# A change to a kernel

A Trainium2 kernel in Tile. Each change is traced through the code before it is run; then its result is given, and at the end why.

## The inputs

From the reference program:

~~~python
D_MODEL = 1024
BATCH = 1
SEQ = 512
DEPTH = 2
N_META = 16
CHUNK = 64
PAD = CHUNK - N_META
D_FF = 2816
EPS = 1e-6
N_MIXERS = 2
N_RET = (DEPTH + 1) // 2
N_GLA = DEPTH // 2
RET_HEADS = 4
RET_DK = D_MODEL // RET_HEADS
RET_DV = 2 * D_MODEL // RET_HEADS
RET_IN = 2 * D_MODEL + 4 * D_MODEL
ROPE_BASE = 10000.0
GLA_HEADS = 4
GLA_DK = D_MODEL // 2 // GLA_HEADS
GLA_DV = D_MODEL // GLA_HEADS
GLA_RANK = 16
GLA_TAU = 16.0
GLA_HK = GLA_HEADS * GLA_DK
GLA_HV = GLA_HEADS * GLA_DV
GLA_IN = 2 * GLA_HK + 2 * GLA_HV + GLA_RANK
kernel_name = "hybrid_retnet_gla_macaron_meta"
_drawn_inputs = setup_inputs
def setup_inputs(seed: int = 0) -> dict:
    key = jax.random.key(seed)
    ks = jax.random.split(key, 20)
    nrm = lambda k, shape, fan_in: jax.random.normal(k, shape, jnp.float32) * (fan_in ** -0.5)
    gain = lambda k, shape: 1.0 + 0.01 * jax.random.normal(k, shape, jnp.float32)
    return {
        "x": jax.random.normal(ks[0], (BATCH, SEQ, D_MODEL), jnp.float32),
        "meta_tokens": jax.random.normal(ks[1], (N_META, D_MODEL), jnp.float32),
        "norm_ffn1": gain(ks[2], (DEPTH, D_MODEL)),
        "ffn1_w_in": nrm(ks[3], (DEPTH, D_MODEL, 2 * D_FF), D_MODEL),
        "ffn1_w_out": nrm(ks[4], (DEPTH, D_FF, D_MODEL), D_FF),
        "norm_mix": gain(ks[5], (DEPTH, D_MODEL)),
        "norm_ffn2": gain(ks[6], (DEPTH, D_MODEL)),
        "ffn2_w_in": nrm(ks[7], (DEPTH, D_MODEL, 2 * D_FF), D_MODEL),
        "ffn2_w_out": nrm(ks[8], (DEPTH, D_FF, D_MODEL), D_FF),
        "ret_w_in": nrm(ks[9], (N_RET, D_MODEL, RET_IN), D_MODEL),
        "ret_head_norm": gain(ks[10], (N_RET, RET_HEADS, RET_DV)),
        "ret_w_out": nrm(ks[11], (N_RET, RET_HEADS * RET_DV, D_MODEL), RET_HEADS * RET_DV),
        "gla_w_in": nrm(ks[12], (N_GLA, D_MODEL, GLA_IN), D_MODEL),
        "gla_w_gate": nrm(ks[13], (N_GLA, GLA_RANK, GLA_HK), GLA_RANK),
        "gla_b_gate": 0.1 * jax.random.normal(ks[14], (N_GLA, GLA_HK), jnp.float32),
        "gla_head_norm": gain(ks[15], (N_GLA, GLA_HEADS, GLA_DV)),
        "gla_w_out": nrm(ks[16], (N_GLA, GLA_HV, D_MODEL), GLA_HV),
        "final_norm": gain(ks[17], (D_MODEL,)),
    }
def setup_inputs(seed=0):
    import zlib
    import numpy as np
    out = dict(_drawn_inputs(seed))
    spreads = {}
    factors = {'norm_ffn1': 6.463,
     'norm_mix': 3.266,
     'norm_ffn2': 26.076,
     'ret_head_norm': 31.301,
     'gla_b_gate': 3.061,
     'gla_head_norm': 64.0,
     'final_norm': 32.907}
    for name, (base, spread) in spreads.items():
        noise = np.random.default_rng([zlib.crc32(name.encode()), seed]).standard_normal(out[name].shape)
        drawn = base * np.exp(spread * noise) if base else spread * noise
        out[name] = __import__('jax').numpy.asarray(drawn.astype(out[name].dtype))
    for name, factor in factors.items():
        out[name] = (out[name] * factor).astype(out[name].dtype)
    return out
~~~

## The kernel

This version passes the check below. Parts that the changes do not touch are left out, as marked.

~~~python
import collections
from contextlib import ExitStack
import numpy as np
import concourse.bass as bass
import concourse.tile as tile
from concourse import mybir
from concourse._compat import with_exitstack
F32 = mybir.dt.float32
F32R = mybir.dt.float32r
I32 = mybir.dt.int32
AF = mybir.ActivationFunctionType
ALU = mybir.AluOpType
P = 128
D = 1024
KD = D // P
NM = 16
T = 528
EPS = 1e-6
NF = 22
GROUPS = ((0, 4), (4, 6), (6, 10), (10, 14), (14, 18), (18, 22))
HALVES = ((0, 264), (264, 528))
GHALVES = ((0, 272), (272, 528))
XHALVES = ((16, 272), (272, 528))
RH, RDV = 4, 512
JT = 112
JW = (112, 112, 112, 112, 80)
CUT = 112
BY_JT = ((0, 112, 4, 448), (448, 80, 1, 80))
BY_P = ((16, 128, 4, 512), (0, 128, 1, 16))
CW = 1024
PW = 512
AHEAD = 5
G_F1, G_MIX, G_F2, G_FIN, G_RH, G_GH, G_BG = 0, 16, 32, 48, 56, 72, 80
NG = 84
class Weights:
    UNIT = ("a11", "s2", "s1", "s3", "a12", "s4", "a22")
    def __init__(self, tc, ctx, raw_bufs=4, bufs=7):
        self.nc = tc.nc
        self.raw_pool = ctx.enter_context(tc.tile_pool(name="wraw", bufs=raw_bufs))
        self.pool = ctx.enter_context(tc.tile_pool(name="wsplit", bufs=bufs))
        self.raw_bufs, self.bufs = raw_bufs, bufs
        self.chunks, self.raw = [], {}
        self.plan, self.parts, self.sums = [], {}, {}
        self.loaded = self.done = self.split = self.taken = 0
        self.live = set()
        self.sum_pool = None
    def add(self, key, ap):
        n = ap.shape[1]
        c = len(self.chunks)
        self.chunks.append(ap)
        for o in range(0, n, PW):
            self.plan.append((key, c, o, min(PW, n - o), o + PW >= n))
    def add_unit(self, key, ap1, ap2, between):
        c = len(self.chunks)
        self.chunks += [ap1, ap2]
        for q in self.UNIT:
            if q == "s3":
                between()
            self.plan.append((key + (q,), c, q, PW, {"s4": c, "a22": c + 1}.get(q)))
    def _load(self):
        while self.loaded < min(self.done + self.raw_bufs, len(self.chunks)):
            ap = self.chunks[self.loaded]
            t = self.raw_pool.tile([P, CW], F32, tag="raw", name=f"raw{self.loaded}")
            self.nc.sync.dma_start(t[:, :ap.shape[1]], ap)
            self.raw[self.loaded] = t
            self.loaded += 1
    def _piece(self, c, q):
        V = self.nc.vector
# ... lines 69 to 73 left out
        if (c, q) not in self.sums:
# ... lines 75 to 77 left out
            t = self.sum_pool.tile([P, PW], F32, tag="wsum", name=f"w{q}_{c}")
# ... lines 79 to 81 left out
    def _split(self, upto):
        oldest = min(self.live, default=self.taken)
        upto = min(upto, len(self.plan), oldest + self.bufs)
        while self.split < upto:
# ... lines 86 to 89 left out
            hi = self.pool.tile([P, PW], F32R, tag="hi", name=f"whi{i}")
            lo = self.pool.tile([P, PW], F32R, tag="lo", name=f"wlo{i}")
# ... lines 92 to 99 left out
    def prime(self, n=None):
        bufs = self.raw_bufs
        self.raw_bufs = n or bufs
        self._load()
        self.raw_bufs = bufs
    def get(self, key):
        i = self.taken
        assert self.plan[i][0] == key, (self.plan[i][0], key)
        n = 1
        while len(key) == len(self.plan[i][0]) and i + n < len(self.plan) and self.plan[i + n][0] == key:
            n += 1
        self.taken += n
        self.live.update(range(i, i + n))
        self._split(i + n)
        return [(j,) + self.parts.pop(j) for j in range(i, i + n)]
    @staticmethod
    def at(w, c):
        _, hi, lo = w[c // PW]
        c %= PW
        return hi[:, c:c + P], lo[:, c:c + P]
    def fetch(self, ahead=AHEAD):
        self._split(self.taken + ahead)
    def free(self, w):
        self.live.difference_update(j for j, _, _ in w)
@with_exitstack
def trunk(ctx, tc, a):
    nc = tc.nc
    V, S, G = nc.vector, nc.scalar, nc.gpsimd
    const = ctx.enter_context(tc.tile_pool(name="const", bufs=1))
    resid = ctx.enter_context(tc.tile_pool(name="resid", bufs=1))
    upool = ctx.enter_context(tc.tile_pool(name="upool", bufs=1))
    tmp = ctx.enter_context(tc.tile_pool(name="tmp", bufs=2))
    acc = ctx.enter_context(tc.tile_pool(name="acc", bufs=4, space=bass.MemoryType.PSUM))
    W = Weights(tc, ctx)
    def plan_ffn(w_in, w_out, layer, which):
        def out(gi, ds):
            f0, f1 = GROUPS[gi]
            for d in ds:
                W.add((which, layer, "o", gi, d), w_out[layer, d, :, f0 * P:f1 * P])
        for gi, (f0, f1) in enumerate(GROUPS):
            if gi == 0:
                for f in range(f0, f1):
                    W.add((which, layer, "g", f), w_in[layer, f])
                    W.add((which, layer, "u", f), w_in[layer, NF + f])
                continue
            ds = list(range(KD))
            per = KD // (f1 - f0)
            for f in range(f0, f1, 2):
                for s, o in (("g", 0), ("u", NF)):
                    mine, ds = ds[:per], ds[per:]
                    W.add_unit((which, layer, s, f), w_in[layer, o + f], w_in[layer, o + f + 1],
                               lambda: out(gi - 1, mine[:per // 2]))
                    out(gi - 1, mine[per // 2:])
        out(len(GROUPS) - 1, range(KD))
    def plan_ro(h):
        for dp in range(4):
            W.add(("ro", h, dp), a["ret_o"][h, dp])
# ... lines 157 to 195 left out
    xa = resid.tile([P, KD, T], F32, name="xa")
    x = [xa[:, d, :] for d in range(KD)]
    xT = a["xT"].rearrange("(d p) t -> p d t", p=P)
    gains = const.tile([P, NG], F32, name="gains")
# ... lines 200 to 205 left out
    ident = const.tile([P, P], F32, name="ident")
    nc.sync.dma_start(ident, a["tri"][0])
    causal = const.tile([P, P], F32, name="causal")
    nc.sync.dma_start(causal, a["tri"][1])
    ones = const.tile([P, P], F32, name="ones")
    V.memset(ones, 1.0)
    half_neg = const.tile([P, 8], F32, name="half_neg")
    V.memset(half_neg, -0.5)
    uh = [upool.tile([P, T], F32R, tag=f"uh{d}", name=f"uh{d}") for d in range(KD)]
    ul = [upool.tile([P, T], F32R, tag=f"ul{d}", name=f"ul{d}") for d in range(KD)]
    rb = upool.tile([P, T], F32, tag="rb", name="rb")
    rc = upool.tile([P, 8], F32, tag="rc", name="rc")
    pend = collections.deque()
    def later(n, fn):
        pend.append([n, fn])
    def hook():
        W.fetch()
        if pend:
            pend[0][0] -= 1
            if pend[0][0] <= 0:
                pend.popleft()[1]()
    def drain_pending():
        while pend:
            pend.popleft()[1]()
    def mm3(ps, lh, ll, rh, rl, start, stop, **kw):
        nc.tensor.matmul(ps, lhsT=lh, rhs=rh, start=start, stop=False, **kw)
        nc.tensor.matmul(ps, lhsT=lh, rhs=rl, start=False, stop=False, **kw)
        nc.tensor.matmul(ps, lhsT=ll, rhs=rh, start=False, stop=stop, **kw)
    def acc_tile(name):
        return acc.tile([P, 2, 512], F32, tag="acc", name=name)
    def proj(ps_out, w, off, nk, xh, xl, rng):
        for k in range(nk):
            mm3(ps_out, *W.at(w, off + k * P),
                xh[k][:, rng[0]:rng[1]], xl[k][:, rng[0]:rng[1]], k == 0, k == nk - 1)
    def split(hi, lo, src):
        S.copy(hi, src)
        V.tensor_sub(lo, src, hi.bitcast(F32))
    def rsqrt_rows(sq, n, width, name, finish):
        w = 88 if n == 264 else 128
        nj = n // w
        st = acc_tile(f"st_{name}")[:, 0, :]
        for j in range(nj):
            nc.tensor.matmul(st[:w, j:j + 1], lhsT=sq[:, j * w:(j + 1) * w], rhs=ones[:, 0:1],
                             start=(j == 0), stop=(j == nj - 1), skip_group_check=True)
        ms = tmp.tile([P, 4], F32, tag="ms", name=f"ms_{name}")
        V.tensor_scalar(ms[:w, :nj], st[:w, :nj], 1.0 / width, EPS, ALU.mult, ALU.add)
        r = tmp.tile([P, 4], F32, tag="r", name=f"r_{name}")
        G.tensor_tensor(r[:w, :nj], ms[:w, :nj], half_neg[:w, :nj], ALU.pow)
        dg = tmp.tile([P, 512], F32, tag="dg", name=f"dg_{name}", bufs=1)
        V.tensor_tensor(dg[:w, :n].rearrange("p (j t) -> p j t", j=nj),
                        ident[:w, :w].unsqueeze(1).broadcast_to([w, nj, w]),
                        r[:w, :nj].unsqueeze(2).broadcast_to([w, nj, w]), ALU.mult)
        def spread():
            bc = acc_tile(f"bc_{name}")[:, 0, :]
            nc.tensor.matmul(bc[:, :n], lhsT=ones[:w, :], rhs=dg[:w, :n], start=True, stop=True)
            finish(bc)
        return spread
    count = [0]
    def enter(gcol, by):
        count[0] += 1
        name = f"n{count[0]}"
        t0 = min(b[0] for b in by)
        sq = tmp.tile([P, T], F32, tag="sqa", name=f"sqa_{name}", bufs=1)
        def scaled(d):
            g = gains[:, gcol + d:gcol + d + 1]
            split_scaled(uh[d][:, t0:], ul[d][:, t0:], x[d][:, t0:], g)
        def squared(d):
            if d == 0:
                S.activation(sq[:, t0:], x[0][:, t0:], AF.Square)
            else:
                t = tmp.tile([P, T], F32, tag="sg", name=f"sq_{name}_{d}")
                S.activation(t[:, t0:], x[d][:, t0:], AF.Square)
                V.tensor_add(sq[:, t0:], sq[:, t0:], t[:, t0:])
            if d == KD - 1:
                later(1, stats)
        def feed(d):
            scaled(d)
            if d >= 2:
                squared(d - 2)
            if d == KD - 1:
                squared(d - 1)
                squared(d)
        def stats():
            st = acc_tile(f"st_{name}")[:, 0, :]
            col, first = 0, True
            cols = []
            for b0, w, nb, _ in by:
                for j in range(nb):
                    nc.tensor.matmul(st[:w, col + j:col + j + 1], lhsT=sq[:, b0 + j * w:b0 + (j + 1) * w],
                                     rhs=ones[:, 0:1], start=first, stop=b0 == by[-1][0] and j == nb - 1,
                                     skip_group_check=True)
                    first = False
                cols.append(col)
                col += nb
            dg = tmp.tile([P, T], F32, tag="dg", name=f"dg_{name}", bufs=1)
            for (b0, w, nb, m), c in zip(by, cols):
                ms = tmp.tile([P, 4], F32, tag="ms", name=f"ms_{name}{c}")
                V.tensor_scalar(ms[:w, :nb], st[:w, c:c + nb], 1.0 / D, EPS, ALU.mult, ALU.add)
                r = rc[:w, c:c + nb]
                G.tensor_tensor(r, ms[:w, :nb], half_neg[:w, :nb], ALU.pow)
                n = m // nb
                V.tensor_tensor(dg[:w, b0:b0 + m].rearrange("p (j t) -> p j t", j=nb),
                                ident[:w, :n].unsqueeze(1).broadcast_to([w, nb, n]),
                                r.unsqueeze(2).broadcast_to([w, nb, n]), ALU.mult)
            def spread():
                for b0, w, nb, m in by:
                    bc = acc_tile(f"bc_{name}_{b0}")[:, 0, :]
                    nc.tensor.matmul(bc[:, :m], lhsT=ones[:w, :], rhs=dg[:w, b0:b0 + m], start=True, stop=True)
                    S.copy(rb[:, b0:b0 + m], bc[:, :m])
            later(2, spread)
        feed.scaled, feed.squared, feed.gcol = scaled, squared, gcol
        return feed
    def split_scaled(hi, lo, src, by_row):
        S.activation(hi, src, AF.Copy, scale=by_row)
        V.scalar_tensor_tensor(lo, src, by_row, hi.bitcast(F32), ALU.mult, ALU.subtract)
    def pair(t, halves):
        return t[:, halves[0][0]:halves[1][1]].rearrange("p (b t) -> p b t", b=2)
    def width(halves):
        return halves[0][1] - halves[0][0]
    def ffn(which, layer, halves, gcol, feed):
        me = f"{which}{layer}"
        (a0, a1), (b0, b1) = halves
        wd = a1 - a0
        with tc.tile_pool(name=f"h_{me}", bufs=10) as hp, tc.tile_pool(name=f"t_{me}", bufs=1) as tp, \
                tc.tile_pool(name=f"s_{me}", bufs=4) as sp:
            W.sum_pool = sp
            th = [tp.tile([P, 4, 264], F32R, tag=f"th{k}", name=f"th{me}{k}") for k in range(4)]
            tl = [tp.tile([P, 4, 264], F32R, tag=f"tl{k}", name=f"tl{me}{k}") for k in range(4)]
            def hidden(f, hh, hl, up):
                hh.append(hp.tile([P, T], F32R, tag="hh", name=f"hh{me}{f}"))
                hl.append(hp.tile([P, T], F32R, tag="hl", name=f"hl{me}{f}"))
                split(hh[-1][:, a0:], hl[-1][:, a0:], up[:, a0:])
            def tiles(s, f):
                return tmp.tile([P, T], F32, tag={"g": "sg", "u": "hf"}[s], name=f"{s}{me}{f}")
            def normed(k, r0, r1):
                t = tmp.tile([P, T], F32, tag=("sqa", "dg")[k // 4], name=f"un{me}{k}_{r0}", bufs=1)
                V.scalar_tensor_tensor(t[:, r0:r1], x[k][:, r0:r1], gains[:, gcol + k:gcol + k + 1], rb[:, r0:r1],
                                       ALU.mult, ALU.mult)
                return t
            def sums(k):
                u1, u2 = normed(k, a0, b1), normed(k + 4, a0, b1)
                t = tp.tile([P, 4, 264], F32, tag="tt", name=f"tt{me}{k}")
                V.tensor_sub(t[:, 0, :wd], u1[:, b0:b1], u1[:, a0:a1])
                V.tensor_sub(t[:, 1, :wd], u2[:, b0:b1], t[:, 0, :wd])
                V.tensor_sub(t[:, 2, :wd], u2[:, b0:b1], u1[:, b0:b1])
                V.tensor_sub(t[:, 3, :wd], u2[:, a0:a1], t[:, 1, :wd])
                split(th[k][:, :, :wd], tl[k][:, :, :wd], t[:, :, :wd])
            def renorm(k, r0, r1):
                t = normed(k, r0, r1)
                split(uh[k][:, r0:r1], ul[k][:, r0:r1], t[:, r0:r1])
            def unit(s, f, first, mid, done):
                xy, zz = acc_tile(f"xy{me}{s}{f}"), acc_tile(f"z{me}{s}{f}")
                ps = {"X": xy[:, 0, :wd], "Y": xy[:, 1, :wd], "Z": zz[:, 0, :wd]}
                su = tp.tile([P, 4, 264], F32, tag="su", name=f"su{me}{s}{f}")
                s1, s5, u2, u3 = (su[:, i, :wd] for i in range(4))
                started = set()
                def quarter(q, into, what):
                    w = W.get((which, layer, s, f, q))
                    for k in range(4):
                        if what[0] == "t":
                            i = int(what[1]) - 1
                            rh, rl = th[k][:, i, :wd], tl[k][:, i, :wd]
                        else:
                            kk = k + 4 * (int(what[1]) - 1)
                            r0, r1 = halves[int(what[2]) - 1]
                            rh, rl = uh[kk][:, r0:r1], ul[kk][:, r0:r1]
                        mm3(ps[into], *W.at(w, k * P), rh, rl, k == 0 and into not in started, k == 3, skip_group_check=True)
                    started.add(into)
                    W.free(w)
                    hook()
                quarter("a11", "X", "b11")
                S.copy(s1, ps["X"])
                quarter("s2", "Y", "t2")
                V.tensor_add(u2, ps["Y"], s1)
                quarter("s1", "Z", "t1")
                S.copy(s5, ps["Z"])
                mid()
                quarter("s3", "Y", "t3")
                V.tensor_add(u3, ps["Y"], s1)
                quarter("a12", "X", "b21")
                done(0, 0, None, ps["X"])
                quarter("s4", "Z", "b22")
                done(0, 1, ps["Z"], u2)
                done(1, 1, u3, s5)
                quarter("a22", "Y", "t4")
                done(1, 0, ps["Y"], s1)
            prev = None
            for gi, (f0, f1) in enumerate(GROUPS):
                hh, hl = [], []
                for f in range(f0, f1 if gi == 0 else f0):
                    ps = {}
                    for s in "gu":
                        w = W.get((which, layer, s, f))
                        ps[s] = acc_tile(f"p{me}{s}{f}")
                        for hf, (r0, r1) in enumerate(halves):
                            proj(ps[s][:, hf, :wd], w, 0, KD, uh, ul, (r0, r1))
                            if hf == 1:
                                W.free(w)
                            hook()
                    if f == 0:
                        drain_pending()
                    sg, up = tiles("g", f), tiles("u", f)
                    V.tensor_mul(pair(sg, halves), ps["g"][:, :, :wd], pair(rb, halves))
                    S.activation(sg[:, a0:], sg[:, a0:], AF.Silu)
                    V.tensor_mul(pair(up, halves), ps["u"][:, :, :wd], pair(rb, halves))
                    V.tensor_mul(up[:, a0:], up[:, a0:], sg[:, a0:])
                    hidden(f, hh, hl, up)
                    sums(f)
                if gi == 0:
                    for k in range(KD):
                        renorm(k, a0, a1)
                    for k in range(4, KD):
                        renorm(k, b0, b1)
                todo = prev or []
                per = KD // (f1 - f0)
                for f in range(f0, f0 if gi == 0 else f1, 2):
                    sg, up = [], []
                    for s in "gu":
                        res = [tiles(s, f + i) for i in range(2)]
                        mine, todo = todo[:per], todo[per:]
                        def done(i, hf, a_, b_):
                            o = res[i][:, halves[hf][0]:halves[hf][1]]
                            if s == "g":
                                if a_ is None:
                                    S.activation(o, b_, AF.Silu)
                                else:
                                    V.tensor_add(o, a_, b_)
                                    S.activation(o, o, AF.Silu)
                            else:
                                g = sg[i][:, halves[hf][0]:halves[hf][1]]
                                if a_ is None:
                                    V.tensor_mul(o, b_, g)
                                else:
                                    V.tensor_add(o, a_, b_)
                                    V.tensor_mul(o, o, g)
                        unit(s, f, gi == 1 and f == f0 and s == "g", lambda: [st() for st in mine[:per // 2]], done)
                        for st in mine[per // 2:]:
                            st()
# ... lines 444 to 453 left out
                else:
                    out_last(key, hh, hl, halves, 0.5)
    def out_steps(name, key, hh, hl, halves, scale, feed, per=1):
        nk, wd = len(hh), width(halves)
        ws = {}
# ... lines 459 to 473 left out
    def out_proj(*args, **kw):
        for st in out_steps(*args, **kw):
            st()
    def out_last(key, hh, hl, halves, scale):
        nk, wd = len(hh), width(halves)
        tail = 4
        sqa = [upool.tile([P, T], F32, tag=f"ul{hf}", name=f"sqf{hf}") for hf in range(2)]
        ws, ps, xg = {}, {}, {}
        out_a = a["out"].rearrange("(d p) t -> p d t", p=P)
        def evac(d, hf):
            r0, r1 = halves[hf]
            V.scalar_tensor_tensor(x[d][:, r0:r1], ps[d][:, hf, :wd], scale, x[d][:, r0:r1], ALU.mult, ALU.add)
            if d == 0:
                S.activation(sqa[hf][:, :wd], x[0][:, r0:r1], AF.Square)
            else:
                t = tmp.tile([P, T], F32, tag="hf", name=f"sqf{hf}_{d}")
                S.activation(t[:, :wd], x[d][:, r0:r1], AF.Square)
                V.tensor_add(sqa[hf][:, :wd], sqa[hf][:, :wd], t[:, :wd])
            if hf == 1:
                xg[d] = upool.tile([P, wd], F32, tag=f"uh{d}", name=f"xg{d}")
                S.activation(xg[d], x[d][:, r0:r1], AF.Copy, scale=gains[:, G_FIN + d:G_FIN + d + 1])
        def first_half(bc):
            r0, r1 = halves[0]
            for q in range(4):
                y = upool.tile([P, T], F32, tag=f"ul{2 + q}", name=f"y{q}")[:, :2 * wd]
                for i in range(2):
                    d = 2 * q + i
                    V.scalar_tensor_tensor(y[:, i * wd:(i + 1) * wd], x[d][:, r0:r1], gains[:, G_FIN + d:G_FIN + d + 1], bc[:, :wd],
                                           ALU.mult, ALU.mult)
                nc.sync.dma_start(out_a[:, 2 * q:2 * q + 2, :], y.rearrange("p (b t) -> p b t", b=2))
        for d in range(KD):
            ws[d] = W.get(key(d))
            ps[d] = acc_tile(f"pl_{d}")
            for hf, (r0, r1) in enumerate(halves[:1 if d >= KD - tail else 2]):
                proj(ps[d][:, hf, :wd], ws[d], 0, nk, hh, hl, (r0, r1))
                if hf == 1:
                    W.free(ws[d])
                hook()
            for hf in range(1 if d >= KD - tail else 2):
                evac(d, hf)
        later(1, lambda: later(1, rsqrt_rows(sqa[0], wd, D, "fa", first_half)))
        for d in range(KD - tail, KD):
            ps[d] = acc_tile(f"pl2_{d}")
            r0, r1 = halves[1]
            proj(ps[d][:, 1, :wd], ws[d], 0, nk, hh, hl, (r0, r1))
            W.free(ws[d])
            hook()
            evac(d, 1)
        drain_pending()
        drain_pending()
        yt = [acc_tile(f"yt{j}") for j in range(2)]
        def turn(d):
            for j in range(2):
                nc.tensor.transpose(yt[j][:, d // 4, (d % 4) * P:(d % 4 + 1) * P], xg[d][:, j * P:(j + 1) * P], ident)
        for d in range(KD - 2):
            turn(d)
        st = acc_tile("st_fb")[:, 0, :]
        for j in range(2):
            nc.tensor.matmul(st[:, j:j + 1], lhsT=sqa[1][:, j * P:(j + 1) * P], rhs=ones[:, 0:1],
                             start=(j == 0), stop=(j == 1), skip_group_check=True)
        for d in range(KD - 2, KD):
            turn(d)
        ms = tmp.tile([P, 4], F32, tag="ms", name="ms_fb")
        V.tensor_scalar(ms[:, :2], st[:, :2], 1.0 / D, EPS, ALU.mult, ALU.add)
        r = tmp.tile([P, 4], F32, tag="r", name="r_fb")
        G.tensor_tensor(r[:, :2], ms[:, :2], half_neg[:, :2], ALU.pow)
        for b in range(2):
            for j in range(2):
                ys = (tmp.tile([P, T], F32, tag="hf", name=f"yb{j}{b}") if j else
                      upool.tile([P, T], F32, tag=f"ul{6 + b}", name=f"yb{j}{b}"))[:, :512]
                if j == 0:
                    S.activation(ys, yt[j][:, b, :], AF.Copy, scale=r[:, j:j + 1])
                else:
                    V.tensor_scalar(ys, yt[j][:, b, :], r[:, j:j + 1], None, ALU.mult)
                nc.sync.dma_start(a["out_b"][j * P:(j + 1) * P, b * 512:(b + 1) * 512], ys)
    def retention(feed):
        with tc.tile_pool(name="retp", bufs=1) as rp:
            og = {}
            def out(h, fd=None):
                out_proj(f"r{h}", lambda dp: ("ro", h, dp), og[h][0], og[h][1], HALVES, 1.0, fd, per=2)
            for h in range(RH):
                tabs, qk = {}, {}
                for i, s in enumerate("qk"):
                    tabs[s] = rp.tile([P, 2, T], F32, tag="rope" + s, name=f"rope{s}{h}")
                    nc.sync.dma_start(tabs[s], a["rope"][h, i])
                def rope(s):
                    ps = []
                    for m in range(2):
                        w = W.get(("rqk", (0 if s == "q" else 8) + 2 * h + m))
                        ps.append(acc_tile(f"p{s}{h}{m}"))
                        for hf, r in enumerate(HALVES):
                            proj(ps[m][:, hf, :264], w, 0, KD, uh, ul, r)
                            if hf == 1:
                                W.free(w)
                            hook()
                    if h == 0 and s == "q":
                        drain_pending()
                    tab = tabs[s]
                    for c in range(2):
                        V.tensor_mul(tab[:, c, :], tab[:, c, :], rb)
                    for m, (ca, cb, op) in enumerate(((0, 1, ALU.subtract), (1, 0, ALU.add))):
                        pa = tmp.tile([P, T], F32, tag="sg", name=f"ra{s}{h}{m}")
                        pb = tmp.tile([P, T], F32, tag="hf", name=f"rb{s}{h}{m}")
                        V.tensor_mul(pair(pa, HALVES), ps[0][:, :, :264], pair(tab[:, ca, :], HALVES))
                        V.tensor_mul(pair(pb, HALVES), ps[1][:, :, :264], pair(tab[:, cb, :], HALVES))
                        V.tensor_tensor(pa, pa, pb, op)
                        qk[s, m] = [rp.tile([P, T], F32R, tag=f"{s}{i}{m}", name=f"{s}{i}{m}_{h}") for i in range(2)]
# ... lines 581 to 586 left out
                for m in range(4):
                    w = W.get(("rv", h, m))
                    pv = acc_tile(f"pv{h}{m}")
                    for hf, r in enumerate(HALVES):
                        proj(pv[:, hf, :264], w, 0, KD, uh, ul, r)
                        if hf == 1:
                            W.free(w)
                        hook()
                    vt.append(rp.tile([P, T], F32, tag=f"gs{m}", name=f"vt{h}{m}"))
                    S.copy(pair(vt[m], HALVES), pv[:, :, :264])
                vh = rp.tile([P, 5, RDV], F32R, tag="vh", name=f"vh{h}")
                vl = rp.tile([P, 5, RDV], F32R, tag="vl", name=f"vl{h}")
                def turn(j):
                    j0, jw = j * JT, JW[j]
                    tv = acc_tile(f"tv{h}{j}")[:, 0, :]
                    for m in range(4):
                        nc.tensor.transpose(tv[:jw, m * P:(m + 1) * P], vt[m][:, j0:j0 + jw], ident)
                    split_scaled(vh[:jw, j, :], vl[:jw, j, :], tv[:jw, :], rc[:jw, j:j + 1])
                ph, pl, sgs = [], [], []
                def score(j):
                    j0, jw = j * JT, JW[j]
                    sc = acc_tile(f"sc{h}{j}")
                    ph.append(rp.tile([P, T - j0], F32R, tag=f"ph{j}", name=f"ph{h}{j}"))
                    pl.append(rp.tile([P, T - j0], F32R, tag=f"pl{j}", name=f"pl{h}{j}"))
                    segs = HALVES if j == 0 else ((j0, T),)
                    n = segs[0][1] - segs[0][0]
                    for b, (i0, i1) in enumerate(segs):
# ... lines 614 to 622 left out
                def gate(m):
                    w = W.get(("rg", h, m))
                    pg = acc_tile(f"pg{h}{m}")
                    sg = rp.tile([P, T], F32, tag=f"gs{m}", name=f"gs{h}{m}")
                    for hf, r in enumerate(HALVES):
                        proj(pg[:, hf, :264], w, 0, KD, uh, ul, r)
                        if hf == 1:
                            W.free(w)
                        hook()
                    V.tensor_mul(pair(sg, HALVES), pg[:, :, :264], pair(rb, HALVES))
                    S.activation(sg, sg, AF.Silu)
                    sgs.append(sg)
# ... lines 635 to 639 left out
                sqs = tmp.tile([P, T], F32, tag="sqa", name=f"osq{h}", bufs=1)
                for m in range(4):
# ... lines 642 to 654 left out
                    t = sqs if m == 0 else tmp.tile([P, T], F32, tag="sg", name=f"osq{h}{m}")
# ... lines 656 to 665 left out
                og[h] = [[rp.tile([P, T], F32R, tag=tags[i][m], name=f"og{i}{h}{m}") for m in range(4)]
                         for i in range(2)]
                def finish(q0, q1, h=h, sgs=sgs):
                    def fin(bc):
                        for m in range(4):
                            t = tmp.tile([P, T], F32, tag="hf", name=f"og{h}{m}{q0}")[:, :q1 - q0]
                            V.tensor_mul(t, sgs[m][:, q0:q1], bc[:, :q1 - q0])
                            split(og[h][0][m][:, q0:q1], og[h][1][m][:, q0:q1], t)
                    return fin
                def stats(sqs=sqs, h=h, finish=finish):
                    for q, (q0, q1) in enumerate(HALVES):
                        later(1, rsqrt_rows(sqs[:, q0:q1], q1 - q0, RDV, f"ro{h}{q}", finish(q0, q1)))
# ... lines 678 to 680 left out
                    drain_pending()
            out(RH - 1, feed)
    def gla(feed):
        with tc.tile_pool(name="glap", bufs=1) as gp:
            masks = gp.tile([P, 7, P], I32, tag="masks", name="masks")
            nc.sync.dma_start(masks, a["lmask"])
            zh = gp.tile([P, T], F32R, tag="goh00", name="zh")
            zl = gp.tile([P, T], F32R, tag="gol00", name="zl")
            A = gp.tile([P, 4, T], F32, tag="A", name="A")
            def proj_tiles(tiles, done_fn):
                for t in tiles:
                    w = W.get(t)
                    ps = acc_tile("pg_" + "_".join(map(str, t)))
                    for hf, (r0, r1) in enumerate(GHALVES):
                        proj(ps[:, hf, :r1 - r0], w, 0, KD, uh, ul, (r0, r1))
                        if hf == 1:
                            W.free(w)
                        hook()
                    done_fn(t, ps)
            def banks(ps, n=256):
                flat = ps.rearrange("p b t -> p (b t)")
                return flat[:, 16:16 + 2 * 496].rearrange("p (b t) -> p b t", b=2)[:, :, :n]
            Q, K, Km = {}, {}, {}
            def gates():
                wg = W.get(("gw",))
                ab = gp.tile([P, 4, T], F32, tag="v0", name="gab")
                for h in range(4):
                    ps = acc_tile(f"gate{h}")
                    for q, (q0, q1) in enumerate(HALVES):
                        mm3(ps[:, q, :q1 - q0], *W.at(wg, h * P),
                            zh[:, q0:q1], zl[:, q0:q1], True, True)
                    b = gains[:, G_BG + h:G_BG + h + 1]
                    S.activation(pair(ab[:, h, :], HALVES), ps[:, :, :264], AF.Abs, bias=b)
                    V.tensor_scalar(pair(A[:, h, :], HALVES), ps[:, :, :264], b, 0.0, ALU.add, ALU.min)
                S.activation(ab, ab, AF.Exp, scale=-1.0)
                S.activation(ab, ab, AF.Ln, bias=1.0)
# ... lines 717 to 721 left out
            FIRST = (0, 768, 512, 1152)
            def qk_done(t, ps):
                kind, h = t[0], t[1] if len(t) > 1 else 0
                if kind == "gz":
                    drain_pending()
                    z = tmp.tile([P, T], F32, tag="hf", name="gz")
# ... lines 728 to 733 left out
                if "Q" not in pr:
                    pr["Q"] = gp.tile([P, 2, 512], F32, tag="Q", name=f"Q{p}")
                    pr["K"] = gp.tile([P, 2, 512], F32, tag="K", name=f"K{p}")
                    pr["Km"] = gp.tile([P, 2, P], F32, tag="Km", name=f"Km{p}")
# ... lines 738 to 744 left out
            def levels(p, filler):
                pr = pairs[p]
                Qt, Kt, Km_ = pr["Q"], pr["K"], pr["Km"]
                Pd = gp.tile([P, 2, 512], F32, tag="Pd", name=f"Pd{p}")
                tot = A[:, 2 * p:2 * p + 2, NM:]
                def tile_scores(name):
                    ps = acc_tile(name)
                    for j in range(2):
                        for J in range(4):
                            nc.tensor.matmul(ps[:, j, J * P:(J + 1) * P], lhsT=Kt[:, j, J * P:(J + 1) * P],
                                             rhs=Qt[:, j, J * P:(J + 1) * P], start=(J == 0), stop=(J == 3),
                                             skip_group_check=True)
                    return ps
# ... lines 758 to 763 left out
                def advance(s, tot, keys=True):
                    nb = 512 // (2 * s)
                    new = gp.tile([P, 2, nb], F32, tag=f"tot{s}", name=f"tot{p}_{s}") if keys else None
# ... lines 767 to 791 left out
                PF = [gp.tile([P, 2, 1280], F32R, tag=f"PF{i}", name=f"PF{i}{p}") for i in range(2)]
# ... lines 793 to 808 left out
                for s in (1, 2, 4, 8):
# ... lines 810 to 814 left out
                    if s < 8:
                        new = gp.tile([P, 2, nb], F32, tag=f"mt{s}", name=f"mt{p}_{s}")
# ... lines 817 to 827 left out
                PM = [gp.tile([P, 2, 512], F32R, tag="QK"[i], name=f"PM{i}{p}") for i in range(2)]
                split(PM[0], PM[1], ps)
                pr.update(PF=PF, PM=PM)
            def values(p):
                pr = pairs[p]
                pr["v"] = [gp.tile([P, 5, 512], F32R, tag=f"v{i}", name=f"v{i}{p}") for i in range(2)]
# ... lines 834 to 836 left out
                for j in range(2):
                    for m in range(2):
                        for hf in range(2):
                            def step(j=j, m=m, hf=hf):
                                if hf == 0:
                                    hold["w"] = W.get(("gv", 2 * p + j, m))
                                    hold["ps"] = acc_tile(f"gv{p}{j}{m}")
                                proj(hold["ps"][:, hf, :264], hold["w"], 0, KD, uh, ul, HALVES[hf])
                                if hf == 1:
                                    W.free(hold["w"])
                                hook()
                                if hf == 1:
                                    if not vt:
                                        tv = gp.tile([P, 4, T], F32, tag="PF0", name=f"vt{p}")
                                        vt.update({(q // 2, q % 2): tv[:, q, :] for q in range(4)})
                                    S.copy(pair(vt[j, m], HALVES), hold["ps"][:, :, :264])
                            steps.append(step)
                def turn(jt):
                    t0, c = (0, 4) if jt == 0 else (NM + (jt - 1) * P, jt - 1)
                    tv = acc_tile(f"tv{p}{jt}")[:, 0, :]
                    for j in range(2):
                        for m in range(2):
                            nc.tensor.transpose(tv[:, (2 * j + m) * P:(2 * j + m + 1) * P], vt[j, m][:, t0:t0 + P], ident)
                    split_scaled(pr["v"][0][:, jt, :], pr["v"][1][:, jt, :], tv, rc[:, c:c + 1])
                steps.append(lambda: [turn(jt) for jt in range(5)])
                return steps
            def gate_steps(p):
                pr = pairs[p]
                pr["sg"] = {}
                steps = []
                for j in range(2):
                    for m in range(2):
                        def step(j=j, m=m):
                            w = W.get(("gg", 2 * p + j, m))
                            pg = acc_tile(f"gg{p}{j}{m}")
                            sg = gp.tile([P, 512], F32, tag=f"gsg{m}", name=f"gsg{p}{j}{m}")
                            for q, (q0, q1) in enumerate(XHALVES):
                                proj(pg[:, q, :q1 - q0], w, 0, KD, uh, ul, (q0, q1))
                                if q == 1:
                                    W.free(w)
                                hook()
                            V.tensor_mul(sg.rearrange("p (b t) -> p b t", b=2), pg[:, :, :256], pair(rb, XHALVES))
                            S.activation(sg, sg, AF.Silu)
                            pr["sg"][j, m] = sg
                        steps.append(step)
                return steps
            def pv(p, j):
                pr = pairs[p]
                h = 2 * p + j
                po = acc_tile(f"go{h}")
                vh, vl = pr["v"]
                for m in range(2):
# ... lines 889 to 895 left out
                ob = gp.tile([P, 2, 512], F32, tag="Pd", name=f"gob{h}")
                V.tensor_copy(ob, po)
                s2 = tmp.tile([P, T], F32, tag="sg", name=f"gs2{h}")
                s1 = tmp.tile([P, T], F32, tag="sqa", name=f"gs1{h}", bufs=1)
# ... lines 900 to 902 left out
                def fin(bc):
                    for m in range(2):
                        gc = gains[:, G_GH + 2 * h + m:G_GH + 2 * h + m + 1]
                        t = tmp.tile([P, 528], F32, tag="hf", name=f"gt{h}{m}")
                        V.scalar_tensor_tensor(t[:, :512], ob[:, m, :], gc, bc, ALU.mult, ALU.mult)
                        V.tensor_mul(t[:, :512], t[:, :512], pr["sg"][j, m])
                        if p == 0:
                            oh = gp.tile([P, T], F32R, tag=f"goh{j}{m}", name=f"goh{h}{m}")
                            ol = gp.tile([P, T], F32R, tag=f"gol{j}{m}", name=f"gol{h}{m}")
                        else:
                            if m == 0:
                                both = gp.tile([P, 4, T], F32R, tag=("A", "v0")[j], name=f"gohl{h}")
# ... lines 915 to 919 left out
            def run(steps):
                for st in steps:
                    st()
# ... lines 923 to 951 left out
                def filler(n=1):
                    for _ in range(n):
                        if queue:
                            queue.popleft()()
# ... lines 956 to 1007 left out
    def cols(w, n):
        m = w.shape[1] // n
        return np.ascontiguousarray(w.reshape(KD, P, m, n).transpose(2, 1, 0, 3)).reshape(m, P, KD * n)
# ... lines 1011 to 1036 left out
def kernel(**inputs):
# ... lines 1038 to 1041 left out
    for name, arr in _layout(inputs).items():
        arrays[f"in_{name}"] = arr
        aps[name] = nc.dram_tensor(f"in_{name}", arr.shape, mybir.dt.from_np(arr.dtype), kind="ExternalInput").ap()
    aps["out"] = nc.dram_tensor("out_0", (D, 256), F32, kind="ExternalOutput").ap()
    aps["out_b"] = nc.dram_tensor("out_1", (256, D), F32, kind="ExternalOutput").ap()
# ... lines 1047 to 1052 left out
~~~

## The check

Each version is built for the chip and then run in the instruction-level simulator with its race detector on. The run must end, and the outputs must be finite and agree with the reference within bounds. A version can fail by a data race, a semaphore race, a deadlock, NaN or inf, wrong values, a read of memory that it has not written, or a refusal by the build. The simulator fills memory that was never written with NaN and refuses most reads of bytes that still belong to an earlier tile. Tile gives a tile its slot at its first write; tiles of one tag take their slots in the order in which the code first writes them, while other ready work may be reordered; a deadlock over slots is found when the kernel is built. The race detector takes semaphore waits and drains, with what follows from them, as order. Queue order serves between TensorE's matmuls and transposes, except in the row-tile case below; on another engine it does not order a compute instruction's write after an earlier compute instruction's read, whatever the distance. It also counts as data races, when nothing orders them, two engines on one PSUM bank and 32-partition quadrant, reads included; two matmuls from different row tiles of one tiling mode into one bank and quadrant; and two Pool instructions in which different Q7 cores both read or both write the same 16 partitions, the cores being counted from each operand's start partition. A wait on an engine's compute instruction covers its earlier compute instructions. Most reads of SBUF or PSUM bytes last written under another tensor's name are refused, padding included.

## Change 1, to the kernel above

~~~diff
--- before.py
+++ after.py
@@ -129,7 +129,7 @@
     resid = ctx.enter_context(tc.tile_pool(name="resid", bufs=1))
     upool = ctx.enter_context(tc.tile_pool(name="upool", bufs=1))
     tmp = ctx.enter_context(tc.tile_pool(name="tmp", bufs=2))
-    acc = ctx.enter_context(tc.tile_pool(name="acc", bufs=4, space=bass.MemoryType.PSUM))
+    acc = ctx.enter_context(tc.tile_pool(name="acc", bufs=2, space=bass.MemoryType.PSUM))
     W = Weights(tc, ctx)
     def plan_ffn(w_in, w_out, layer, which):
         def out(gi, ds):
@@ -215,6 +215,7 @@
     ul = [upool.tile([P, T], F32R, tag=f"ul{d}", name=f"ul{d}") for d in range(KD)]
     rb = upool.tile([P, T], F32, tag="rb", name="rb")
     rc = upool.tile([P, 8], F32, tag="rc", name="rc")
+    count = [0]
     pend = collections.deque()
     def later(n, fn):
         pend.append([n, fn])
@@ -231,8 +232,20 @@
         nc.tensor.matmul(ps, lhsT=lh, rhs=rh, start=start, stop=False, **kw)
         nc.tensor.matmul(ps, lhsT=lh, rhs=rl, start=False, stop=False, **kw)
         nc.tensor.matmul(ps, lhsT=ll, rhs=rh, start=False, stop=stop, **kw)
+    other = {}
+    def psum_pool(kind):
+        pool = tc.tile_pool(name=f"{kind}{count[0]}", bufs=4 if kind == "single" else 2, space=bass.MemoryType.PSUM)
+        count[0] += 1
+        return pool
     def acc_tile(name):
+        other["turn"] = not other.get("turn")
+        if other["kind"] == "pair" and other["turn"]:
+            return other["pool"].tile([P, 2, 512], F32, tag="acc", name=name)
         return acc.tile([P, 2, 512], F32, tag="acc", name=name)
+    def bank(name):
+        if other["kind"] == "pair":
+            return acc.tile([P, 2, 512], F32, tag="acc", name=name)[:, 0, :]
+        return other["pool"].tile([P, 512], F32, tag="bank", name=name)
     def proj(ps_out, w, off, nk, xh, xl, rng):
         for k in range(nk):
             mm3(ps_out, *W.at(w, off + k * P),
@@ -243,7 +256,7 @@
     def rsqrt_rows(sq, n, width, name, finish):
         w = 88 if n == 264 else 128
         nj = n // w
-        st = acc_tile(f"st_{name}")[:, 0, :]
+        st = bank(f"st_{name}")
         for j in range(nj):
             nc.tensor.matmul(st[:w, j:j + 1], lhsT=sq[:, j * w:(j + 1) * w], rhs=ones[:, 0:1],
                              start=(j == 0), stop=(j == nj - 1), skip_group_check=True)
@@ -256,11 +269,10 @@
                         ident[:w, :w].unsqueeze(1).broadcast_to([w, nj, w]),
                         r[:w, :nj].unsqueeze(2).broadcast_to([w, nj, w]), ALU.mult)
         def spread():
-            bc = acc_tile(f"bc_{name}")[:, 0, :]
+            bc = bank(f"bc_{name}")
             nc.tensor.matmul(bc[:, :n], lhsT=ones[:w, :], rhs=dg[:w, :n], start=True, stop=True)
             finish(bc)
         return spread
-    count = [0]
     def enter(gcol, by):
         count[0] += 1
         name = f"n{count[0]}"
@@ -286,7 +298,7 @@
                 squared(d - 1)
                 squared(d)
         def stats():
-            st = acc_tile(f"st_{name}")[:, 0, :]
+            st = bank(f"st_{name}")
             col, first = 0, True
             cols = []
             for b0, w, nb, _ in by:
@@ -309,7 +321,7 @@
                                 r.unsqueeze(2).broadcast_to([w, nb, n]), ALU.mult)
             def spread():
                 for b0, w, nb, m in by:
-                    bc = acc_tile(f"bc_{name}_{b0}")[:, 0, :]
+                    bc = bank(f"bc_{name}_{b0}")
                     nc.tensor.matmul(bc[:, :m], lhsT=ones[:w, :], rhs=dg[:w, b0:b0 + m], start=True, stop=True)
                     S.copy(rb[:, b0:b0 + m], bc[:, :m])
             later(2, spread)
@@ -327,8 +339,9 @@
         (a0, a1), (b0, b1) = halves
         wd = a1 - a0
         with tc.tile_pool(name=f"h_{me}", bufs=10) as hp, tc.tile_pool(name=f"t_{me}", bufs=1) as tp, \
-                tc.tile_pool(name=f"s_{me}", bufs=4) as sp:
+                tc.tile_pool(name=f"s_{me}", bufs=4) as sp, psum_pool("single") as pp:
             W.sum_pool = sp
+            other.update(kind="single", pool=pp)
             th = [tp.tile([P, 4, 264], F32R, tag=f"th{k}", name=f"th{me}{k}") for k in range(4)]
             tl = [tp.tile([P, 4, 264], F32R, tag=f"tl{k}", name=f"tl{me}{k}") for k in range(4)]
             def hidden(f, hh, hl, up):
@@ -354,8 +367,7 @@
                 t = normed(k, r0, r1)
                 split(uh[k][:, r0:r1], ul[k][:, r0:r1], t[:, r0:r1])
             def unit(s, f, first, mid, done):
-                xy, zz = acc_tile(f"xy{me}{s}{f}"), acc_tile(f"z{me}{s}{f}")
-                ps = {"X": xy[:, 0, :wd], "Y": xy[:, 1, :wd], "Z": zz[:, 0, :wd]}
+                ps = {b: bank(f"{b}{me}{s}{f}")[:, :wd] for b in "XYZ"}
                 su = tp.tile([P, 4, 264], F32, tag="su", name=f"su{me}{s}{f}")
                 s1, s5, u2, u3 = (su[:, i, :wd] for i in range(4))
                 started = set()
@@ -393,21 +405,30 @@
             for gi, (f0, f1) in enumerate(GROUPS):
                 hh, hl = [], []
                 for f in range(f0, f1 if gi == 0 else f0):
-                    ps = {}
+                    ps, outs = {}, {}
                     for s in "gu":
                         w = W.get((which, layer, s, f))
-                        ps[s] = acc_tile(f"p{me}{s}{f}")
+                        if (2 * f + (s == "u")) % 3 < 2:
+                            t = acc_tile(f"p{me}{s}{f}")
+                            ps[s] = [t[:, hf, :wd] for hf in range(2)]
+                            outs[s] = [(t[:, :, :wd], lambda t: pair(t, halves))]
+                        else:
+                            ps[s] = [bank(f"p{me}{s}{f}{hf}")[:, :wd] for hf in range(2)]
+                            outs[s] = [(ps[s][hf], lambda t, hf=hf: t[:, halves[hf][0]:halves[hf][1]])
+                                       for hf in range(2)]
                         for hf, (r0, r1) in enumerate(halves):
-                            proj(ps[s][:, hf, :wd], w, 0, KD, uh, ul, (r0, r1))
+                            proj(ps[s][hf], w, 0, KD, uh, ul, (r0, r1))
                             if hf == 1:
                                 W.free(w)
                             hook()
                     if f == 0:
                         drain_pending()
                     sg, up = tiles("g", f), tiles("u", f)
-                    V.tensor_mul(pair(sg, halves), ps["g"][:, :, :wd], pair(rb, halves))
+                    for o, view in outs["g"]:
+                        V.tensor_mul(view(sg), o, view(rb))
                     S.activation(sg[:, a0:], sg[:, a0:], AF.Silu)
-                    V.tensor_mul(pair(up, halves), ps["u"][:, :, :wd], pair(rb, halves))
+                    for o, view in outs["u"]:
+                        V.tensor_mul(view(up), o, view(rb))
                     V.tensor_mul(up[:, a0:], up[:, a0:], sg[:, a0:])
                     hidden(f, hh, hl, up)
                     sums(f)
@@ -527,7 +548,7 @@
                 nc.tensor.transpose(yt[j][:, d // 4, (d % 4) * P:(d % 4 + 1) * P], xg[d][:, j * P:(j + 1) * P], ident)
         for d in range(KD - 2):
             turn(d)
-        st = acc_tile("st_fb")[:, 0, :]
+        st = bank("st_fb")
         for j in range(2):
             nc.tensor.matmul(st[:, j:j + 1], lhsT=sqa[1][:, j * P:(j + 1) * P], rhs=ones[:, 0:1],
                              start=(j == 0), stop=(j == 1), skip_group_check=True)
@@ -547,7 +568,8 @@
                     V.tensor_scalar(ys, yt[j][:, b, :], r[:, j:j + 1], None, ALU.mult)
                 nc.sync.dma_start(a["out_b"][j * P:(j + 1) * P, b * 512:(b + 1) * 512], ys)
     def retention(feed):
-        with tc.tile_pool(name="retp", bufs=1) as rp:
+        with tc.tile_pool(name="retp", bufs=1) as rp, psum_pool("pair") as pp:
+            other.update(kind="pair", pool=pp)
             og = {}
             def out(h, fd=None):
                 out_proj(f"r{h}", lambda dp: ("ro", h, dp), og[h][0], og[h][1], HALVES, 1.0, fd, per=2)
@@ -598,7 +620,7 @@
                 vl = rp.tile([P, 5, RDV], F32R, tag="vl", name=f"vl{h}")
                 def turn(j):
                     j0, jw = j * JT, JW[j]
-                    tv = acc_tile(f"tv{h}{j}")[:, 0, :]
+                    tv = bank(f"tv{h}{j}")
                     for m in range(4):
                         nc.tensor.transpose(tv[:jw, m * P:(m + 1) * P], vt[m][:, j0:j0 + jw], ident)
                     split_scaled(vh[:jw, j, :], vl[:jw, j, :], tv[:jw, :], rc[:jw, j:j + 1])
@@ -681,7 +703,8 @@
                     drain_pending()
             out(RH - 1, feed)
     def gla(feed):
-        with tc.tile_pool(name="glap", bufs=1) as gp:
+        with tc.tile_pool(name="glap", bufs=1) as gp, psum_pool("pair") as pp:
+            other.update(kind="pair", pool=pp)
             masks = gp.tile([P, 7, P], I32, tag="masks", name="masks")
             nc.sync.dma_start(masks, a["lmask"])
             zh = gp.tile([P, T], F32R, tag="goh00", name="zh")
@@ -853,7 +876,7 @@
                             steps.append(step)
                 def turn(jt):
                     t0, c = (0, 4) if jt == 0 else (NM + (jt - 1) * P, jt - 1)
-                    tv = acc_tile(f"tv{p}{jt}")[:, 0, :]
+                    tv = bank(f"tv{p}{jt}")
                     for j in range(2):
                         for m in range(2):
                             nc.tensor.transpose(tv[:, (2 * j + m) * P:(2 * j + m + 1) * P], vt[j, m][:, t0:t0 + P], ident)
~~~

### Trace

1. Hunks in order.
- `acc` pool: `bufs` 4 to 2, tag "acc", tile [P,2,512] fp32.
- `count` moves above `pend`; it only feeds names.
- New `psum_pool`, `bank`, and a routed `acc_tile`; `bank` and `acc_tile` read or fill `other`.
- `rsqrt_rows`, `stats`, both `spread`s: `st` and `bc` come from `bank`.
- `ffn` opens `psum_pool("single")` (tag "bank", 4 slots) and sets `other`.
- `unit`: X, Y, Z become three `bank` tiles.
- Group 0 of `ffn`: `ps[s]` is an acc tile or two bank tiles; the `rb` multiplies loop over `outs`.
- `out_last`: `st_fb` comes from `bank`.
- `retention`, `gla`: open `psum_pool("pair")` (tag "acc", 2 slots); `tv` comes from `bank`.

2. Space. The Trainium skill, "PSUM — Partial Sum Buffer", gives 8 banks of 2 KiB per partition. An acc tile is 2×512×4 = 4096 B, so `acc` holds 8192 B. Single: 4×2048 = 8192 B. Pair: 2×4096 = 8192 B. Either total is 16384 B, exactly the limit, with one phase pool open at a time. It fits.

3. Is `other["kind"]` set before its first read? `acc_tile` and `bank` both index it. In `enter`, PSUM is touched only in `stats`, queued by `later(1, stats)`, which runs from `hook()` or `drain_pending()`. The printed callers of these lie inside `ffn`, `retention`, `gla` and `out_last`, which `ffn` calls, after `other.update`. The top-level sequence and `out_steps` are left out. A `stats` queued at the end of one phase and run in the next picks the pool at call time, and in `ffn` and `retention` its `spread` has run by `if f == 0: drain_pending()` or `if h == 0 and s == "q"`.

4. Group 0 of `ffn`, kind "single": `acc_tile` always returns `acc`. The index `2*f + (s=="u")` runs 0..7; mod 3 gives 0,1,2,0,1,2,0,1. So f0: acc, acc; f1: g banks, u acc; f2: g acc, u banks; f3: acc, acc. In f0 both acc slots are held until the `tensor_mul`s, which need `rb`. Hook 1 runs `stats` (bank 1), hook 3 runs `spread` (banks 2, 3), so `rb` does not need an acc slot. In f1, g takes two banks and u takes the slot that f0's g freed. No trip holds more than two acc tiles or two projection banks. Views: `t[:, :, :wd]` against `pair(...)` is [P,2,wd]; the bank branch binds `hf=hf` and slices `halves[hf]`, width `wd`. Every column of `sg` from `a0` is written before `Silu` reads it, and every column of `up` from `a0` before it is multiplied by `sg`.

5. `unit`. Three of four bank slots per unit. The next X takes the fourth; the next Y needs the previous X released, last read in `done(0, 0, None, ps["X"])`; the next Z needs the previous Y or Z, read in `done(1, 0, ...)` and `done(0, 1, ...)`. All those reads are coded earlier and need no new `bank` slot. Accumulation: `start` is set only on `k == 0 and into not in started`, once per tile, and each of X, Y, Z still has a bank to itself, so no start clears another group's bits. `mid()` uses `out_steps`, whose body is left out; with kind "single" any `acc_tile` there draws on the two acc slots, which the unit leaves free.

6. `out_last`, acc slots. Each `pl_d` is evacuated in its own trip; for d = 4..7 only half 0, and `pl2_d` is a new tile. Trip d needs `pl_{d-2}` released by `evac`, which precedes it. The "fa" `st` and `bc` are banks. `yt0` and `yt1` then take both acc slots and stay until the last scale; `st_fb` must be live beside them, and `st = bank("st_fb")` takes it from the single pool, where `out_last` runs inside the `with` of `ffn`. No cycle.

7. Pair mode, retention. `acc_tile` alternates pp and acc; `bank` always takes acc and leaves "turn" alone. First trip, h = 0, s = "q": `pq00` and `pq01` land in different pools whatever the parity, so acc holds one of them until the rope multiplies, which need `rb`. One acc slot remains for `st`, `bc`, `bc`. Case pq00 in acc: `st` is written after hook 1, released by the `tensor_scalar` reads; the first `bc` takes that slot, `S.copy(rb...)` frees it, the second `bc` follows. Case pq01 in acc: `st` takes slot 0, `pq01` slot 1, the `bc`s pass through slot 0 in turn. Both close on `S.copy(rb[:, b0:b0 + m], bc[:, :m])`, which waits on nothing later.

8. Does s = "k" overflow? Its acc tile needs one free slot; the q tile's reads are coded before it. With a pending `rsqrt_rows` spread from the previous head, `bc` is read by `fin` at once, through tmp tag "hf" tiles that `split` consumes immediately. In `rope` the hooks run before `pa` and `pb` exist, so one projection tile plus one `bc` make two acc slots. `tv` is read by `split_scaled` in the same `turn(j)`; five turns pass through two slots serially. `pv` and `pg` live for one trip plus the hooks inside it. The bodies of `score` and the value loop are left out.

9. Pair mode, gla. `proj_tiles` holds one `ps` during hooks; the first hook runs `stats` and `qk_done` for "gz" drains `spread`, both with that tile held, leaving at least one acc slot, as in step 7. `gate{h}` is consumed per trip. `values` steps hold `hold["ps"]` from hf = 0 to hf = 1, and `filler` may interleave them with `tile_scores`. With only `acc_tile` calls between, alternation sends successive tiles to the two pools in turn. A cycle needs a third acc tile while two are held for later readers; `turn(jt)` holds none between calls, and `po` is copied out by `V.tensor_copy(ob, po)`. The deciding order in `levels` and the driver is left out.

10. Races and stale reads. Each bank tile fills a whole 2 KiB bank and acc tiles are two banks, so two live tiles share no bank; Tile orders slot reuse on the release of the earlier tile. The split `tensor_mul`s each take one PSUM input on VectorE and write disjoint columns. `st[:w, :nj]`, `bc[:, :n]` and `tv[:jw, :]` are read over the ranges their own matmuls write. Column-wise `st` groups start once per fresh bank, later columns find cleared bits and overwrite. No explicit wait was removed.

11. Weighing. No fault follows from the printed lines. The riskiest new access is the third PSUM tile beside long-lived acc tiles: `st_fb` beside `yt`, closed by `st = bank("st_fb")`, and the `bc` chain in the one spare acc slot, closed by the `S.copy` into `rb`. The remaining exposure is a slot deadlock in unprinted pair-mode code, then a build refusal at the exact PSUM limit. The forecast is a pass.

Verdict before the run: it passes the check (chance of passing: 70 in 100).

### Result

The version passed the check.

## Why change 1 passed

A near version deadlocked:

~~~text
DeadlockException: Deadlock detected!
Tile ropeq1_5936 (needed by I-5937, InstDMACopy from kernel.py::580) is waiting for a slot of tag 'ropeq' of pool 'retp' (bufs=1); all of that tag's slots are held by ropeq0_4933.
Tile ropek1_5938 (needed by I-5939, InstDMACopy from kernel.py::580) is waiting for a slot of tag 'ropek' of pool 'retp' (bufs=1); all of that tag's slots are held by ropek0_4935.
Tile bc_n2_448_5049 (needed by I-5050, InstMatmult from kernel.py::325) is waiting for a slot of tag 'acc' of pool 'pair4' (bufs=2); all of that tag's slots are held by pq00_4937, pq01_5011.
[cut]
~~~

From that version to this one:

~~~diff
--- before.py
+++ after.py
@@ -245,5 +245,5 @@
     def bank(name):
         if other["kind"] == "pair":
-            return acc_tile(name)[:, 0, :]
+            return acc.tile([P, 2, 512], F32, tag="acc", name=name)[:, 0, :]
         return other["pool"].tile([P, 512], F32, tag="bank", name=name)
     def proj(ps_out, w, off, nk, xh, xl, rng):
~~~

The near version's cycle lies in the first `rope("q")` trip of `retention`. `pq00` and `pq01` stay live until the rope multiplies, which need `rb`, and `rb` is written by `S.copy(rb[:, b0:b0 + m], bc[:, :m])` from two `bc` tiles (`BY_JT` starts 0 and 448). The rule comes from the code and the message: a tile waits for a slot of its own pool's tag, so free slots in the other pool do not help.

In the near version `bank` called `acc_tile(name)`, which flips `other["turn"]`. The message shows `pq00_4937` and `pq01_5011` both in `pair4`, so an odd number of flips lay between them, likely the `st` of `stats`. The next flip sends the first `bc` to `acc`, and the one after sends `bc_n2_448_5049` to `pair4`. Both slots there wait on `rb`, which waits on that `bc`. The `ropeq1` and `ropek1` waits likely follow from this cycle.

Here `return acc.tile([P, 2, 512], F32, tag="acc", name=name)[:, 0, :]` leaves "turn" alone. `pq00` and `pq01` land in different pools, and `st` and both `bc` tiles pass in turn through the spare `acc` slot. In the original kernel the single pool with `bufs=4` left two slots beside the projections. The pass is a build and simulator result; the chip was not run.

The trace in hindsight. Step 7 decided it: "`bank` always takes acc and leaves "turn" alone", with both parities followed to the copy into `rb`; that is the cycle the near version hit. Step 11 listed `st_fb` first and this chain second. Steps 3, 5, 8 and 9 rested on left-out lines (the driver, `out_steps`, `score`, `levels`). Step 4's count of two `bc` banks assumed the `by` passed for `ffn`, which is not printed. The pass settles those doubts for the build and simulator, and also the fit at exactly 16384 B of PSUM per partition.

To carry over. When one PSUM pool is split into smaller pools chosen by an alternating flag, replay every allocation call, including those fired from deferred hooks, and track the flag. Check that a tile needed to release long-lived tiles never lands in the pool those tiles fill.
